# A change to a kernel

A Trainium2 kernel in raw Bass. Each change is traced through the code before it is run; then its result is given, and at the end why.

## The inputs

From the reference program:

~~~python
D_MODEL = 1024
BATCH = 1
SEQ = 512
DEPTH = 1
CTX_LEN = 256
GRID_W = 64
NORM_EPS = 1e-6
RW_HEAD = 64
RW_HEADS = D_MODEL // RW_HEAD
RW_DIM = RW_HEADS * RW_HEAD
RW_DECAY_LORA = 64
RW_AAA_LORA = 64
RW_GATE_LORA = 128
RW_GN_EPS = 64e-5
RW_COLS = 3 * RW_DIM + 2 * RW_DECAY_LORA + 2 * RW_AAA_LORA + RW_GATE_LORA
RW_SPLITS = (RW_DIM, 2 * RW_DIM, 3 * RW_DIM, 3 * RW_DIM + 2 * RW_DECAY_LORA, 3 * RW_DIM + 2 * RW_DECAY_LORA + 2 * RW_AAA_LORA)
SSM_DIM = 2 * D_MODEL
SSM_HEAD = 64
SSM_HEADS = SSM_DIM // SSM_HEAD
SSM_GROUPS = 4
SSM_HPG = SSM_HEADS // SSM_GROUPS
SSM_STATE = 128
SSM_CONV = 5
SSM_CHUNK = 128
SSM_BC = SSM_GROUPS * SSM_STATE
SSM_CONV_DIM = SSM_DIM + 2 * SSM_BC
SSM_COLS = SSM_DIM + SSM_CONV_DIM + 2 * SSM_HEADS
GATE_COLS = 2 * D_MODEL
N_IN = RW_COLS + SSM_COLS + GATE_COLS
IN_SPLITS = (RW_COLS, RW_COLS + SSM_COLS)
N_EXPERTS = 16
EXPERT_FF = 1024
EC_CAPACITY = 2
F32 = jnp.float32
RET_HEADS = 4
RET_DK = 128
GDN_HEADS = 4
GDN_DK = 128
def setup_inputs(seed=0):
    out = dict(first_inputs(seed))
    for name, value in second_inputs(seed + 1).items():
        if name != "x":
            out[name + "_2"] = value
    return out
def setup_inputs(seed=0):
    import zlib
    import numpy as np
    out = dict(_drawn_inputs(seed))
    spreads = {}
    factors = {'norm2_post': 7.26,
     'rw_w2': 2.853,
     'rw_a0': 2.948,
     'rw_ln_w': 5.894,
     'rw_ln_b': 4.918,
     'ssm_conv_b': 2.711,
     'ssm_d': 4.277,
     'ssm_norm': 3.924,
     'mod_b_2': 3.171,
     'norm_mix_w_2': 6.648,
     'gdn_a_log_2': 3.306,
     'gdn_norm_w_2': 8.0,
     'norm_ffn_w_2': 4.952,
     'b_group_2': 7.866,
     'b_router_2': 27.464}
    for name, (base, spread) in spreads.items():
        noise = np.random.default_rng([zlib.crc32(name.encode()), seed]).standard_normal(out[name].shape)
        drawn = base * np.exp(spread * noise) if base else spread * noise
        out[name] = jnp.asarray(drawn.astype(out[name].dtype))
    for name, factor in factors.items():
        out[name] = (out[name] * factor).astype(out[name].dtype)
    return out
~~~

## The kernel

This version passes the check below. Parts that the changes do not touch are left out, as marked.

~~~python
from contextlib import ExitStack, contextmanager
import numpy as np
import concourse.bass as bass
from concourse import mybir
F32 = mybir.dt.float32
U32 = mybir.dt.uint32
ALU = mybir.AluOpType
ACT = mybir.ActivationFunctionType
AX = mybir.AxisListType
P = 128
D = 1024
KC = D // P
# ... lines 13 to 21 left out
PAIRS = D // P
# ... lines 23 to 322 left out
def rwkv(nc, cst, hT, xw, xa, xg, slabs, lora, pars, ya_dram, mods):
# ... lines 324 to 339 left out
    with ExitStack() as keep:
# ... lines 341 to 372 left out
        ps = keep.enter_context(nc.psum_tensor("rw_ps", [P, 8, 512], F32))
# ... lines 374 to 395 left out
        with stage(nc) as (s, block, _):
# ... lines 397 to 456 left out
            def _(pe):
                where = {(1, 0): ps[:, 0, :], (1, 1): ps[:, 3, 0:256], (2, 0): ps[:, 1, :], (2, 1): ps[:, 3, 256:512], (0, 0): ps[:, 2, :]}
                def project_part(j, part, k0, k1):
                    for k in range(k0, k1):
                        tokens = hT[:, k, CTX:NT] if part == 0 else hT[:, k, 0:CTX]
                        mm = pe.matmul(where[j, part], w[:, k, P * j:P * j + P], tokens, start=k == 0, stop=k == KC - 1)
                    if k1 == KC:
                        mm.then_inc(s.named(f"projected{j}{part}"), 1)
# ... lines 465 to 570 left out
                        u = 4 * q + x
                        for h in range(2):
                            mm = pe.matmul(ps[rows(h), 6 + q % 2, P * x:P * x + n], tk[0:64, u, h, 0:64], tk[0:64, u, h, P:P + n], start=True, stop=True)
                    mm.then_inc(s.mr_done, 1)
                def new_part(c):
                    for g in range(3):
                        if g == 2:
                            pe.wait_ge(s.mr_kept, 6 * c + 5)
                        for u in range(8 * g, 8 * g + 8):
                            for h in range(2):
                                mm = pe.matmul(ps[rows(h), 4 + g, cols(u % 8)], tk[:, u, h, P:192], tk[:, u, h, 64:P], start=True, stop=True)
                        mm.then_inc(s.n_done, 1)
                def scan_step(c, step):
                    for d in range(2):
                        u = unit(d, step)
                        if step > 1:
                            pe.wait_ge(state_ready[d], 10 * c + step - 1)
                        if step + 1 < RW_NCH:
                            for h in range(2):
                                mm = pe.matmul(ps[rows(h), SCAN[d], 0:64], tk[rows(h), u, 0, 0:64], state(d, step)[rows(h), :], start=True, stop=True)
                            mm.then_inc(scan_done[d], 1)
                        if step <= 8:
                            v = RW_NCH * d + step - 1 + RW_CC
                            for h in range(2):
                                pe.matmul(ps[rows(h), Y, cols(step - 1)], tk[:, v, h, 192:256], tk[:, v, h, 64:P],
                                          start=step == 1 and d == 0, stop=False, skip_group_check=True)
                        if step >= RW_CC:
                            end = step == RW_NCH - 1 and d == 1
                            for h in range(2):
                                mm = pe.matmul(ps[rows(h), Y, cols(order[d][step] - RW_CC)], tk[rows(h), u, 1, 0:64], state(d, step)[rows(h), :],
                                               start=False, stop=end, skip_group_check=True)
                            if end:
                                mm.then_inc(s.y_done, 1)
                for c in range(-1, PAIRS):
                    core, p = c >= 0, c + 1
                    prep = p < PAIRS
                    if core:
                        near(c)
                        if c:
                            turn_y(c - 1)
                        pe.wait_ge(s.prepared, c + 1)
                        pe.matmul(ps[:, 3, :], halves, ksum[:, :], start=True, stop=True).then_inc(s.bonus_done, 1)
                        turn_v(c)
                    if prep:
                        pe.wait_ge(lora_in[p % 2], 16 * (p // 2) + 16)
                        if core:
                            pe.wait_ge(s.bonus_kept, c + 1)
                            pe.wait_ge(s.near_kept, 3 * c + 3)
                        lora_products(p, 0)
                        pe.wait_ge(s.w_in, 16 * p + 16)
                        project_part(1, 0, 0, 3)
                        pe.wait_ge(s.gates, 4 * p + 2)
                        lora_products(p, 1)
                    if core:
                        keys(c, 0)
                    if prep:
                        project_part(1, 0, 3, 5)
                    if core:
                        keys(c, 1)
                    if prep:
                        project_part(1, 0, 5, 8)
                    if core:
                        keys(c, 2)
                    if prep:
                        pe.wait_ge(s.gates, 4 * p + 4)
                        project_part(1, 1, 0, 5)
                    if core:
                        keys(c, 3)
                    if prep:
                        project_part(1, 1, 5, 8)
                        project_part(0, 0, 0, 1)
                    if core:
                        keys(c, 4)
                    if prep:
                        project_part(0, 0, 1, 3)
                    if core:
                        keys(c, 5)
                        value_part(c)
                    if prep:
                        project_part(0, 0, 3, 4)
# ... lines 651 to 662 stand in the diff
                        pe.wait_ge(s.rhs_kept, 3 * c + 3)
                        wu(c, 0)
                    for q in range(6):
                        if core and q < 5:
                            wu(c, q + 1)
# ... lines 668 to 675 stand in the diff
                        new_part(c)
                        pe.wait_ge(s.mr_kept, 6 * c + 6)
                        pe.wait_ge(s.n_kept, 3 * c + 3)
                    if prep:
                        pe.wait_ge(s.kk_done, p + 1)
# ... lines 681 to 691 stand in the diff
                        pe.wait_ge(s.own_in, 32 * c + 32)
                        pe.matmul(ps[:, GATE, :], gw[:, :], xg[:, CTX:NT], start=True, stop=True).then_inc(s.gate_done, 1)
                turn_y(LAST)
            @block.scalar
            def _(act):
                def gates(p, d):
                    act.wait_ge(s.lora_done, 2 * p + d + 1)
                    par = pars2[:, p % 2, :]
                    for j, (dst, bias) in enumerate(((sgs, W0 + d), (aas, A0 + d))):
                        act.activation(dst[:, d, CTX:NT], ps[:, (XW, XA)[j], :], ACT.Sigmoid, bias=par[:, bias:bias + 1])
                        act.activation(dst[:, d, 0:CTX], ps[:, XC, CTX * j:CTX * j + CTX], ACT.Sigmoid, bias=par[:, bias:bias + 1]).then_inc(s.gates, 1)
                def centre(p, j, part, dst, src):
                    act.wait_ge(s.named(f"projected{j}{part}"), p + 1)
                    act.activation(dst, src, ACT.Copy, scale=rest[:, j:j + 1]).then_inc(s.named(f"centred{j}{part}"), 1)
                def factors(p, d):
                    act.wait_ge(s.exponents, 2 * p + d + 1)
                    if d == 0:
                        act.wait_ge(s.kk_summed, p + 1)
                        act.activation(e1[:, :], qq[:, :], ACT.Exp, scale=-KAPPA).then_inc(s.first_exp, 1)
                    else:
                        act.activation(e1[:, :], ee[:, :], ACT.Exp, scale=KAPPA).then_inc(s.first_exp, 1)
                    act.wait_ge(s.first_exp, 2 * p + d + 1)
                    act.activation(qq[:, :], qq[:, :], ACT.Exp, scale=KAPPA)
                    act.activation(ee[:, :], ee[:, :], ACT.Exp, scale=-KAPPA).then_inc(s.factors, 1)
                def keep_near(c, g):
                    act.wait_ge(s.near_done, 3 * c + g + 1)
                    for x in range(4):
                        blocks = ps[quarter(x), g, :].rearrange("p (u i) -> p i u", i=64)[:, quarter(x % 2), :]
                        act.copy(diag[quarter(x), :, eight(g)], blocks).then_inc(s.diag_kept, 1)
                    for h in range(2):
                        far = ps[quarter(2 * h), g, :].rearrange("p (u i) -> p u i", i=64)[:, :, 32:64]
                        ins = act.copy(mid[quarter(2 * h), eight(g), :], far)
                    ins.then_inc(s.near_kept, 1)
                def deviation(c):
                    act.wait_ge(s.variance, c + 1)
                    act.activation(st[:, 2, :], st[:, 2, :], ACT.Sqrt).then_inc(s.deviation, 1)
                def keep_wu(c, q):
                    for h in range(2):
                        act.wait_ge(s.wu_done, 12 * c + 2 * q + h + 1)
                        act.copy(tk[0:64, quad(q), h, 0:P], ps[0:64, 4 + h, :].rearrange("p (u n) -> p u n", n=P)).then_inc(s.wu_kept, 1)
                for c in range(-1, PAIRS):
                    core, p = c >= 0, c + 1
                    prep = p < PAIRS
                    par = pars2[:, p % 2, :]
                    if core:
                        keep_near(c, 0)
                        keep_near(c, 1)
                        if c:
                            deviation(c - 1)
                        keep_near(c, 2)
                        for h in range(2):
                            act.wait_ge(s.v_turned, 2 * c + h + 1)
                            turned = chunks(ps[64:P, 4 + 2 * h:6 + 2 * h, :].rearrange("p b n -> p (b n)")[:, 0:NT])
                            for d in range(2):
                                act.copy(tk[64:P, of_dir(d), h, 64:P], turned).then_inc(s.v_kept, 1)
                    if prep:
                        act.wait_ge(par_in[p % 2], 16 * (p // 2) + 16)
                        act.wait_ge(s.rest_ready, p + 1)
                        gates(p, 0)
                        gates(p, 1)
                    if core:
                        for q in range(6):
                            act.wait_ge(s.tokens, 6 * c + q + 1)
                            act.copy(tk[:, quad(q), :, P:192], ps[:, 6, :].rearrange("p (u h k) -> p u h k", h=2, k=64))
                            act.copy(kx[:, quad(q), 0:64], ps[:, 7, 256 * (q % 2):256 * (q % 2) + 256].rearrange("p (u k) -> p u k", k=64)).then_inc(s.tokens_kept, 1)
                    if prep:
                        centre(p, 1, 0, kc[:, CTX:NT], ps[:, 0, :])
                        centre(p, 1, 1, kc[:, 0:CTX], ps[:, 3, 0:256])
                    if core:
                        for g in range(3):
                            act.wait_ge(s.rhs_done, 3 * c + g + 1)
                            act.copy(kx[:, eight(g), 64:P], chunks(ps[:, 4 + g, :])).then_inc(s.rhs_kept, 1)
                        act.wait_ge(s.turned, 2 * c + 2)
                        for d, src in enumerate((by_col, by_row)):
                            for x in range(4):
                                act.copy(xt[quarter(x), of_dir(d), quarter(x % 2)], src[quarter(x), of_dir(d), :]).then_inc(s.xt_ready, 1)
                        act.wait_ge(s.mid_done, c + 1)
                        for h in range(2):
                            hi = quarter(2 * h + 1)
                            act.copy(mid[hi, 0:16, :], ps[hi, 7, :].rearrange("p (u c) -> p u c", c=32)).then_inc(s.mid_kept, 1)
                            act.copy(mid[hi, 16:24, :], ps[hi, 4, 0:256].rearrange("p (u c) -> p u c", c=32)).then_inc(s.mid_kept, 1)
                    if prep:
# ... lines 774 to 782 left out
                    if prep:
# ... lines 784 to 788 left out
                    if prep:
# ... lines 790 to 795 left out
                    if prep:
# ... lines 797 to 804 left out
            def _(dve):
# ... lines 806 to 880 left out
                for c in range(-1, PAIRS):
                    core, p = c >= 0, c + 1
                    prep = p < PAIRS
                    par = pars2[:, p % 2, :]
                    if prep:
# ... lines 886 to 892 left out
                    if prep:
# ... lines 894 to 901 left out
                    if prep:
# ... lines 903 to 907 left out
                    if prep:
# ... lines 909 to 917 left out
                    if prep:
# ... lines 919 to 922 left out
                    if prep:
# ... lines 924 to 927 left out
                    if prep:
# ... lines 929 to 932 left out
                    if prep:
# ... lines 934 to 937 left out
                    if prep:
# ... lines 939 to 942 left out
                    if prep:
# ... lines 944 to 947 left out
                    if prep:
# ... lines 949 to 965 left out
                    if prep:
# ... lines 967 to 2592 left out
~~~

## The check

Each version is built for the chip and then run in the instruction-level simulator with its race detector on. The run must end, and the outputs must be finite and agree with the reference within bounds. A version can fail by a data race, a semaphore race, a deadlock, NaN or inf, wrong values, a read of memory that it has not written, or a refusal by the build. The simulator fills memory that was never written with NaN and refuses most reads of bytes that still belong to an earlier tile.

## Change 1, to the kernel above

~~~diff
--- before.py
+++ after.py
@@ -651,12 +651,13 @@
                     if core:
                         join_first(c)
                     if prep:
-                        project_part(0, 0, 4, 7)
+                        project_part(0, 0, 4, 8)
+                        project_part(2, 0, 0, 4)
                     if core:
                         join_second(c)
                     if prep:
-                        project_part(0, 0, 7, 8)
-                        project_part(2, 0, 0, 2)
+                        project_part(2, 0, 4, 8)
+                        project_part(2, 1, 0, 8)
                         kk_sums(p)
                     if core:
                         pe.wait_ge(s.xt_ready, 12 * c + 12)
@@ -668,8 +669,6 @@
                         if prep:
                             if q == 4:
                                 kk_spread(p)
-                            if q % 2:
-                                project_part(2, 0, 2 + q // 2, 3 + q // 2)
                         if core:
                             mr(c, q)
                     if core:
@@ -681,11 +680,6 @@
                     for step in range(1, RW_NCH):
                         if core:
                             scan_step(c, step)
-                        if prep:
-                            if step <= 3:
-                                project_part(2, 0, 4 + step, 5 + step)
-                            elif step <= 7:
-                                project_part(2, 1, 2 * step - 8, 2 * step - 6)
                         if core and step >= 2 and step < 10:
                             modulate(c, step - 2)
                     if core:
~~~

### Trace

1. The diff, hunk by hunk.
 - Hunk 1a: before `join_second(c)`, `project_part(0, 0, 4, 7)` becomes `(0, 0, 4, 8)`, followed by `project_part(2, 0, 0, 4)`. Banks 2 and 1; semaphore `projected00`.
 - Hunk 1b: after `join_second(c)`, `project_part(2, 0, 4, 8)` and `project_part(2, 1, 0, 8)` now precede `kk_sums(p)`. Bank 1, and bank 3 columns 256:512; semaphores `projected20`, `projected21`.
 - Hunk 2: the q loop loses its pieces of (2, 0).
 - Hunk 3: the scan loop loses the last pieces of (2, 0) and all of (2, 1).

2. The k ranges. For (0, 0) the calls now give 0-1, 1-3, 3-4, 4-8, if the earlier calls stand: eight products, start at k=0, stop at k=7. For (2, 0): 0-4, 4-8. For (2, 1): 0-8. Before the change, (2, 0) had 0-2, then q=1,3,5 gave k=2,3,4, then steps 1,2,3 gave k=5,6,7; (2, 1) had steps 4 to 7 with k=0-2, 2-4, 4-6, 6-8. Every k is still covered once, and `if k1 == KC` still fires once per part. In each call `mm` is bound, because no range is empty. Values and semaphore counts are unchanged: each `projected` semaphore goes up by 1 per p.

3. The operands. `w[:, k, P * j:P * j + P]` with j=2 is the same weight tile, and `pe.wait_ge(s.w_in, 16 * p + 16)` stands ahead of `project_part(1, 0, 0, 3)` in the same trip, so all of w is present. `hT` is read as before. Later overwriting of `w` must follow the projections; moving reads earlier only relaxes that. No operand is new to the engine.

4. Bank 1, for (2, 0). Does an earlier reader still hold it? `keep_near(c, 1)` reads `ps[quarter(x), 1, :]`, and PE has passed `pe.wait_ge(s.near_kept, 3 * c + 3)` near the top of the trip. The lora banks XW, XA and XC are read by `gates`, and PE has passed `pe.wait_ge(s.gates, 4 * p + 4)` before (1, 1). The previous trip's (2, 0) reader sits behind `near`, which itself rewrites bank 1. Where `join_first` and `join_second` write is among the left-out lines. On the printed lines bank 1 is free at the new place, for c=-1 as for c=3.

5. Bank 3, for (2, 1). The map reads `(1, 1): ps[:, 3, 0:256]` and `(2, 1): ps[:, 3, 256:512]`: two halves of one 2 KiB bank, on all 128 partitions, hence all four quadrants. The reader of the first half is on ScalarE: `centre(p, 1, 1, kc[:, 0:CTX], ps[:, 3, 0:256])`, which waits `projected11` at p+1 and increments `centred11`. The question is which PE wait puts the first product of (2, 1) after that read.

6. Before the change. (2, 1) began at scan step 4, after `pe.wait_ge(s.kk_done, p + 1)` at the head of the scan. By its name and place, that wait follows work on the centred keys, so it comes after `kc` was made from bank 3. The moved call no longer has that wait in front of it; it stands before `kk_sums(p)`, the q loop and the `kk_done` wait.

7. The first trip by hand, c=-1, core False, p=0. PE runs: wait `lora_in` 16, `lora_products(0, 0)`, wait `w_in` 16, (1, 0) k 0-3, wait `gates` 2, `lora_products(0, 1)`, (1, 0) k 3-8, wait `gates` 4, (1, 1) k 0-8 with `projected11` = 1, (0, 0) k 0-8, (2, 0) k 0-8, (2, 1) k 0-8, `kk_sums(0)`. All of `keys`, `value_part`, `join_first` and `join_second` are skipped, since each stands under `if core`. `project_part`, printed whole, contains no wait. So from the `gates` 4 wait to the first product of (2, 1) PE waits for nothing.

8. ScalarE in that trip: after the fourth `gates` increment it goes to `centre(p, 1, 0, ...)`, then waits `projected11` at 1 and reads bank 3, columns 0:256. `gates` 4 precedes this read on ScalarE, so it says nothing about it. The `centred11` increment is met by no PE wait between. The read of bank 3 and PE's writes to bank 3 from (2, 1) are therefore unordered.

9. Does the time between close it? Sixteen 512-column products stand between the end of (1, 1) and the start of (2, 1), so the read will likely be over. That is a likelihood of timing; no semaphore guarantees it. Do the disjoint columns close it? The Trainium skill's PSUM page states that two engines on one bank and quadrant at once collide even at disjoint columns, a TensorE write against a ScalarE read included, and that the guard must be by bank and quadrant. They do not.

10. Core trips, say c=3, p=4. `mid_kept` is incremented on ScalarE after both centres, and a wait on it inside `join_second` would put (2, 1) behind the read. Those bodies are left out, so this is open; the first trip has no such call and needs none of it.

11. Other users of bank 3 near the new place. The bonus product writes `ps[:, 3, :]` and `pe.wait_ge(s.bonus_kept, c + 1)` precedes the projections: closed. `kk_sums` and `kk_spread` have left-out bodies; should they write bank 3 or bank 1 they would now meet the readers of the finished (2, 0) and (2, 1), which is not decidable here. A first_mm of (2, 1) clears written bits of the whole bank, but (1, 1) has finished accumulating by then, so its sums stand.

12. Deadlock: the moved products add no wait and only raise `projected20` and `projected21` sooner; PE gets to its later waits with fewer things before them. The printed lines show no cycle. Space and operands are unchanged, so the build has nothing new to refuse.

13. Forecast. Values and counts hold, and no wait is newly unsatisfiable. The fault that remains is bank 3: in the first trip PE's (2, 1) writes are not ordered with ScalarE's read of the keys in the other half of the bank, because the `kk_done` wait now comes after them. It is present on every schedule as a missing order, even if the times seldom overlap. The race detector is expected to report a PSUM bank conflict; the doubt is whether it holds disjoint columns of one bank against each other without overlap in time.

Verdict before the run: it fails with a data race (chance of passing: 22 in 100).

### Result

The version failed with a data race.

~~~text
PsumBankConflict: PSUM bank conflict (core 0): PE WRITE(rw_ps) and the earlier DVE READ(rw_ps) both use PSUM bank 3, partitions 0-31, and nothing orders them: the earlier instruction is DVE instruction #101 and engine PE is only synchronized with DVE instructions through #97.
Prior Instruction I-8641 : DVE TensorScalarPtr wait:S[dve_link_8628]>=4 out=[dt.float32@rw_k_set:[[768, 128], [1, 255]]] in=[dt.float32@rw_ps_set+1537:[[4096, 128], [1, 255]], dt.float32@rw_par_set+3:[[32, 128], [1, 1]], dt.float32@rw_k_set:[[768, 128], [1, 255]]] op0=AluOpType.mult reverse0=False op1=AluOpType.add reverse1=False apply_transpose=False is_tensor_scalar_addr=False is_scalar_tensor_tensor=True is_tensor_tensor_scan=False negate_second_output=False  update:S[dve_link_8628]++1
Current Instruction I-1263 :  PE Matmult out=[dt.float32@rw_ps_set+1792:[[4096, 128], [1, 256]]] in=[dt.float32@hT_221_set:[[6144, 128], [1, 256]], dt.float32@rw_w_set+256:[[3072, 128], [1, 128]]] start_tensor_calc=True stop_tensor_calc=False tile_size=(128, 128) tile_position=(0, 0) 
~~~

## Trying a fix

Steps 6 to 8 found the missing order; the message's reader is DVE #101, not ScalarE. Its input +1537 is bank 3, column 1, and PE's +1792 is column 256, k=0 of (2, 1). PE knows DVE only through #97. `project_part(2, 1, 0, 8)` must follow the `kk_done` wait.

~~~diff
--- before.py
+++ after.py
@@ -658,5 +658,4 @@
                     if prep:
                         project_part(2, 0, 4, 8)
-                        project_part(2, 1, 0, 8)
                         kk_sums(p)
                     if core:
@@ -678,4 +677,5 @@
                     if prep:
                         pe.wait_ge(s.kk_done, p + 1)
+                        project_part(2, 1, 0, 8)
                     for step in range(1, RW_NCH):
                         if core:
~~~

The wait on `kk_done` stood before (2, 1) in the passing kernel, and with core False no other printed wait did, so it should again order the key reads. The eight products stay together, and `projected21` still rises once. Part (2, 0) keeps its early place. The remaining risk is a left-out body, likely `join_second`, using bank 1, or a core-trip reader of bank 3 that only the scan's waits covered. Chance of passing: 87 in 100.

The patched version passed the check.

The pass shows that something PE now meets before (2, 1) orders the bank-3 pair. On the first trip `kk_done` is the only printed wait in the stretch that (2, 1) moved past, but the bodies of `kk_sums` and `kk_spread` are left out and may hold waits too. That `kk_done` alone orders the reads rests on left-out lines, since its increment is not printed. The patched version was not run on a chip. It cures the fault. "Must follow" is too strong, as any PE wait that covers the bank-3 reads would do. It gives up (2, 1) ahead of the q loop. "no other printed wait did" is false: the `lora_in`, `w_in` and `gates` waits stood before it too, but they do not order these reads.

## Why change 1 failed

The deciding rule stands in the message and on the Trainium skill's PSUM page: engines are kept apart by bank and quadrant, so disjoint columns do not help. In the first kernel (2, 1) began at scan step 4, after `kk_sums(p)` and `pe.wait_ge(s.kk_done, p + 1)`.

On a chip the missing order is a hazard: the skill page measures TensorE writes against VectorE reads in one bank and quadrant as `PSUM_COLLISION` with wrong data. Whether the two would overlap in time here was not run.

The trace in hindsight. Steps 6, 7 and 9 decided it: the wait left behind, no wait in `project_part`, and columns that do not excuse the pair. Step 5 took ScalarE's `centre(p, 1, 1, ...)` for the only reader of that half, which is false; the message names a VectorE read of the same half, whose code is left out. By the printed lines the ScalarE read is unordered in the first trip too, as steps 7 and 8 show, but the message reports only the VectorE pair. Step 12 says that PE reaches its later waits "with fewer things before them", which is false: the moved products now stand ahead of the `kk_done` wait, and in core trips ahead of the `xt_ready` and `rhs_kept` waits. The run reported no deadlock, and `project_part` holds no wait.

Step 13's doubt about disjoint columns is settled: the checker objects. Steps 4, 10 and 11 left doubts on unseen lines; the patched version keeps (2, 0) early in bank 1 and passes.

To carry over. When matmuls are moved earlier past a call or wait, list every ScalarE and VectorE read or write of the PSUM bank and quadrants they write, other columns included, and find the wait that still orders each against the moved writes.
